# A change to a kernel

A Trainium2 kernel in raw Bass. Each change is traced through the code before it is run; then its result is given, and at the end why.

## The inputs

From the reference program:

~~~python
D_MODEL = 1024
BATCH = 1
SEQ = 256
DEPTH = 2
N_MIXERS = 2
N_RWKV_LAYERS = (DEPTH + 1) // 2
N_GMLP_LAYERS = DEPTH // 2
N_MEM = 256
RWKV_HEAD = 64
RWKV_HEADS = D_MODEL // RWKV_HEAD
LORA_DECAY = 64
LORA_AAA = 64
LORA_GATE = 160
GN_EPS = 64e-5
GMLP_CHUNK = 128
GMLP_WIDTH = 2 * D_MODEL
GMLP_GROUP_DIM = 128
GMLP_GROUPS = GMLP_WIDTH // GMLP_GROUP_DIM
XATTN_HEADS = 4
XATTN_HEAD_DIM = D_MODEL // XATTN_HEADS
D_FF = 2816
RMS_EPS = 1e-6
N_A_LAYERS = DEPTH // 2
N_B_LAYERS = DEPTH - N_A_LAYERS
A_HEADS = 8
A_KEY_DIM = 128
A_VAL_DIM = D_MODEL // A_HEADS
A_FORGET_DIM = A_HEADS * A_KEY_DIM
A_VAL_WIDTH = A_HEADS * A_VAL_DIM
A_IN_WIDTH = 2 * A_FORGET_DIM + 2 * A_VAL_WIDTH
A_CHUNK = 64
B_WINDOWS = (128, 512, 2048)
B_DILATIONS = (1, 4, 16)
B_GROUPS = 3
B_HEADS = 16
B_HEAD_DIM = D_MODEL // B_HEADS
B_QKV_WIDTH = B_GROUPS * B_HEADS * B_HEAD_DIM
B_BLOCK = 128
NUM_BUCKETS = 32
MAX_DISTANCE = 2048
EPS = 1e-6
_drawn_inputs = setup_inputs
def setup_inputs(seed=0):
    out = dict(first_inputs(seed))
    for name, value in second_inputs(seed + 1).items():
        if name != "x":
            out[name + "_2"] = value
    return out
def setup_inputs(seed=0):
    import zlib
    import numpy as np
    out = dict(_drawn_inputs(seed))
    spreads = {}
    factors = {'mem_norm': 4.624,
     'xattn_norm': 7.285,
     'rwkv_w1': 3.633,
     'rwkv_w2': 3.595,
     'rwkv_k_k': 2.846,
     'rwkv_ln_b': 6.795,
     'gmlp_v_norm': 5.664,
     'k_gain_2': 4.108,
     'b_q_gain_2': 3.857}
    for name, (base, spread) in spreads.items():
        noise = np.random.default_rng([zlib.crc32(name.encode()), seed]).standard_normal(out[name].shape)
        drawn = base * np.exp(spread * noise) if base else spread * noise
        out[name] = __import__('jax').numpy.asarray(drawn.astype(out[name].dtype))
    for name, factor in factors.items():
        out[name] = (out[name] * factor).astype(out[name].dtype)
    return out
~~~

## The kernel

This version passes the check below. Parts that the changes do not touch are left out, as marked.

~~~python
from contextlib import ExitStack
import math
import numpy as np
import concourse.bass as bass
from concourse import mybir
F32 = mybir.dt.float32
F32R = mybir.dt.float32r
I32 = mybir.dt.int32
ALU = mybir.AluOpType
ACT = mybir.ActivationFunctionType
AX = mybir.AxisListType
P = 128
T = 256
D = 1024
NC = D // P
F = 2816
FC = F // P
RING = 4
WIDE = FC // 2
EPS = 1e-6
KB = 1024
class Steps:
    def __init__(self, sem, counts):
        self.sem, self.counts, self.n = sem, counts, 0
    def done(self, ins, label):
        ins.then_inc(self.sem, 1)
        self.n += 1
        self.counts[label] = self.n
    def wait(self, eng, label):
        eng.wait_ge(self.sem, self.counts.get(label, 1))
class Stage:
    def __init__(self, name, tiles, per_tile, width):
        self.name, self.tiles, self.per_tile, self.width = name, tiles, per_tile, width
        self.slabs = tiles * per_tile
        self.iters = self.slabs // RING
        assert self.slabs % RING == 0
def pack_columns(names_and_widths):
    at, out = 0, {}
# ... lines 39 to 50 left out
COL, N_COLS = pack_columns(VECTORS)
# ... lines 52 to 54 left out
GROUPS = 3
# ... lines 56 to 93 left out
def plan(blocks):
    st = []
    for b in blocks:
        if b.startswith("ffn"):
            st.append(Stage(f"ffn_in{b[3]}", 2 * FC, 1, 8))
            st.append(Stage(f"ffn_out{b[3]}", NC, 2, WIDE))
# ... lines 100 to 117 left out
    for s in st:
        if s.name not in seen:
            seen.add(s.name)
            out.append(s)
    base, row = 0, {8: 0, WIDE: 0}
    for s in out:
        s.base, s.row = base, row[s.width]
# ... lines 125 to 131 left out
GAIN_OF = {"ffn0": "ffn1_norm0", "rwkv": "mix_norm0", "xattn0": "xattn_norm0", "ffn1": "ffn2_norm0",
# ... lines 133 to 136 left out
def run(eng, stage, body, between=None):
    if between:
        assert stage.iters == 2
        body(0, stage.width)
        between()
        body(1, stage.ahead)
        return
    full = stage.iters if stage.ahead == stage.width else stage.iters - 1
    if full > 1:
        with eng.Fori(0, full) as i:
            body(i, stage.width)
    elif full == 1:
        body(0, stage.width)
    if full < stage.iters:
        body(stage.iters - 1, stage.ahead)
def bcast(ap, n):
    return ap.unsqueeze(1).broadcast_to([P, n, ap.shape[-1]])
class Resources:
    def __init__(self, nc, ctx, io, counts):
# ... lines 156 to 158 left out
        def sem(name):
            return ctx.enter_context(nc.semaphore(name))
        self.raw = sb("raw", [P, RING, WIDE * P])
        self.hi = sb("hi", [P, RING, WIDE * P], F32R)
        self.lo = sb("lo", [P, RING, WIDE * P], F32R)
        self.X = sb("X", [P, NC, T])
# ... lines 165 to 172 left out
        self.base = -(-nc.sbuf_base // 64) * 64
        self.room = nc.sbuf_usable_end - self.base
        self.arena = sb("arena", [P, (self.room - 128) // 4])
        self.limit = self.room - 128
        self.Hh = self.at("Hh", 0, [P, NC, T], F32R)
        self.Hl = self.at("Hl", 8 * KB, [P, NC, T], F32R)
        self.memk = self.at("memk", 16 * KB, [P, NC, T])
        self.memv = self.at("memv", 24 * KB, [P, 2, D])
        self.Kh = self.at("Kh", 16 * KB, [P, NC, T], F32R)
        self.Kl = self.at("Kl", 24 * KB, [P, NC, T], F32R)
        self.RKV = self.at("RKV", 84 * KB, [P, T])
        self.gate = self.at("gate", 32 * KB, [P, 2, T])
        self.sgate = self.at("sgate", 34 * KB, [P, 2, T])
# ... lines 186 to 193 stand in the diff
        self.hi_ready = sem("hi_ready")
        self.lo_ready = sem("lo_ready")
        self.slab_used = sem("slab_used")
        self.banks_freed = sem("banks_freed")
        self.h_hi, self.h_lo = sem("h_hi_ready"), sem("h_lo_ready")
        self.kv_hi, self.kv_lo = sem("kv_hi_ready"), sem("kv_lo_ready")
        self.sq_ready, self.sq_added = sem("square_ready"), sem("square_added")
        self.ss_ready, self.std_ready, self.rstd_ready = sem("sumsq_ready"), sem("std_ready"), sem("rstd_ready")
        self.gate_scaled, self.silu_done = sem("gate_scaled"), sem("silu_done")
        self.a_ready, self.ah_ready, self.al_ready = sem("a_ready"), sem("ah_ready"), sem("al_ready")
        self.gelu_done = sem("gelu_done")
        self.proj_act = sem("projection_activated")
        self.loaded = sem("small_loads")
        self.masks_loaded = sem("masks_loaded")
# ... lines 208 to 213 stand in the diff
        self.out_stored = sem("out_stored")
        self.pe_done = Steps(sem("mixer_products"), counts.setdefault("mixer_products", {}))
        self.act_done = Steps(sem("mixer_activations"), counts.setdefault("mixer_activations", {}))
        self.dve_done = Steps(sem("mixer_vectors"), counts.setdefault("mixer_vectors", {}))
        self.pool_done = Steps(sem("mixer_pool"), counts.setdefault("mixer_pool", {}))
        self.loads_before = 0
    def at(self, name, offset, shape, dt=F32):
        size = 4 * int(np.prod(shape[1:]))
        assert offset + size <= self.limit, (name, offset, size, self.limit)
        return self.nc.alloc_sbuf_tensor_at(name, shape, dt, offset=self.base + offset)
    def mask(self, name, n=1):
        i = MASKS.index(name)
# ... lines 226 to 230 left out
class Shared:
# ... lines 232 to 238 left out
    def act_hi(self, act, s, q, width, turn):
# ... lines 240 to 243 left out
        if not (isinstance(s, int) and s < RING):
            act.wait_ge(k.slab_used, s - (RING - 1))
        act.activation(k.hi[:, q, :w], k.raw[:, q, :w], ACT.Copy).then_inc(k.hi_ready, 1)
    def dve_lo(self, dve, s, q, width):
# ... lines 248 to 252 left out
        dve.tensor_tensor(k.lo[:, q, :w], k.raw[:, q, :w], k.hi[:, q, :w].bitcast(F32),
                          ALU.subtract).then_inc(k.lo_ready, 1)
    def sp_stage(self, sp, st):
        k = self.k
        src, w = (k.io["w8"], 8 * P) if st.width == 8 else (k.io["w11"], WIDE * P)
        def body(i, shift):
            for q in range(RING):
                s = st.base + RING * i + q
                if not (isinstance(s, int) and s < RING):
                    sp.wait_ge(k.lo_ready, s - (RING - 1))
                sp.dma_start(k.raw[:, q, :w], src[bass.ds(st.row + shift + RING * i + q, 1), :, :].rearrange(
                    "a p w -> p (a w)")).then_inc(k.landed[q], 16)
        if st.name == "gmlp_uv":
            half = st.iters // 2
            with sp.Fori(0, half) as i:
                body(i, RING * half)
            with sp.Fori(half, st.iters) as i:
                body(i, -RING * half)
            return
        first = 1 if st.base == 0 else 0
        if first:
            body(0, 0)
        if st.iters - first > 1:
            with sp.Fori(first, st.iters) as i:
                body(i, 0)
        elif st.iters > first:
            body(first, 0)
# ... lines 280 to 282 left out
    def pe_slab(self, pe, s, bank, moving, ready=None, chunks=range(NC), first=True, whole=True, spare=3):
        k, q = self.k, s % RING
        pe.wait_ge(k.lo_ready, s + 1)
        pe.wait_ge(k.banks_freed, RING + s + 1 - spare)
        out = bank[:, :T]
        for kc in chunks:
# ... lines 289 to 291 left out
            wh, wl = (w[:, q, kc * P:(kc + 1) * P] for w in (k.hi, k.lo))
            last = kc == NC - 1
            pe.matmul(out, wh, xh, start=first and kc == 0, stop=False)
            pe.matmul(out, wh, xl, start=False, stop=False)
            mm = pe.matmul(out, wl, xh, start=False, stop=last)
        if whole:
            mm.then_inc(k.slab_used, 1)
    def pe_keep_awake(self, pe, n, weights, moving=None):
        still = self.k.mask("identity", 2).rearrange("p a t -> p (a t)")
        for _ in range(n):
            pe.matmul(self.k.bank[5][:, :T], weights, still if moving is None else moving, start=True, stop=True)
    def keys_hi(self, act, c):
        k = self.k
        act.activation(k.Kh[:, c, :], k.X[:, c, :], ACT.Copy, scale=k.v1("kv_norm", c)).then_inc(k.kv_hi, 1)
    def keys_lo(self, dve, c):
        k = self.k
        dve.wait_ge(k.kv_hi, c + 1)
        dve.scalar_tensor_tensor(k.Kl[:, c, :], k.X[:, c, :], k.v1("kv_norm", c), k.Kh[:, c, :].bitcast(F32),
                                 ALU.mult, ALU.subtract).then_inc(k.kv_lo, 1)
    def act_stage(self, act, st, follow=None, between=None, split_first=False):
        k = self.k
        def body(i, ahead):
            for q in range(RING):
                if follow and not split_first:
                    follow(i, q)
                self.act_hi(act, st.base + RING * i + q + RING, q, ahead, st.base // RING + i + 1)
                if follow and split_first:
                    follow(i, q)
        run(act, st, body, between)
    def pe_stage(self, pe, st, moving, ready, between=None, after_first=None, late=False, rest=False, chunks_first=False, pair=False):
        k = self.k
        def first_pair(middle):
            for chunks in (range(st.width - 1), range(st.width - 1, st.width)):
                if chunks.start and middle:
                    middle()
                for q in range(2):
                    s, last = st.base + q, chunks.stop == st.width
                    if not last:
                        pe.wait_ge(k.lo_ready, s + 1)
                        pe.wait_ge(k.banks_freed, s + 1)
                    for kc in chunks:
                        ready(0, kc)
                        xh, xl = moving(0, kc)
                        wh, wl = (w[:, q, kc * P:(kc + 1) * P] for w in (k.hi, k.lo))
                        pe.matmul(k.bank[q][:, :T], wh, xh, start=kc == 0, stop=False)
                        pe.matmul(k.bank[q][:, :T], wh, xl, start=False, stop=False)
                        mm = pe.matmul(k.bank[q][:, :T], wl, xh, start=False, stop=last)
                    if last:
                        mm.then_inc(k.slab_used, 1)
        def body(i, skip=0, parted=False):
            for q in range(skip, RING):
                s, kg = st.base + RING * i + q, q % st.per_tile
                pe.wait_ge(k.lo_ready, s + 1)
                if kg == 0:
                    pe.wait_ge(k.banks_freed, s + 1)
                out = k.bank[q - kg][:, :T]
                for kc in range(st.width):
                    if q < st.per_tile:
                        ready(kg, kc)
                    xh, xl = moving(kg, kc)
                    wh, wl = (w[:, q, kc * P:(kc + 1) * P] for w in (k.hi, k.lo))
                    first, last = kg == kc == 0, kg == st.per_tile - 1 and kc == st.width - 1
                    pe.matmul(out, wh, xh, start=first, stop=False)
                    if parted and q == RING - 1 and kc == 3:
                        for cols in (slice(0, T - 64), slice(T - 64, T)):
                            pe.matmul(out[:, cols], wh, xl[:, cols], start=False, stop=False)
                    else:
                        pe.matmul(out, wh, xl, start=False, stop=False)
                    mm = pe.matmul(out, wl, xh, start=False, stop=last)
                mm.then_inc(k.slab_used, 1)
        def by_chunks():
            for kc in range(st.width):
                ready(0, kc)
                for q in range(RING):
                    if kc == 0:
                        pe.wait_ge(k.lo_ready, st.base + q + 1)
                        pe.wait_ge(k.banks_freed, st.base + q + 1)
                    xh, xl = moving(0, kc)
                    wh, wl = (w[:, q, kc * P:(kc + 1) * P] for w in (k.hi, k.lo))
                    pe.matmul(k.bank[q][:, :T], wh, xh, start=kc == 0, stop=False)
                    pe.matmul(k.bank[q][:, :T], wh, xl, start=False, stop=False)
                    mm = pe.matmul(k.bank[q][:, :T], wl, xh, start=False, stop=kc == st.width - 1)
                    if kc == st.width - 1:
                        mm.then_inc(k.slab_used, 1)
        if between:
            assert st.iters == 2
            body(0)
            between()
            body(1)
        elif chunks_first:
            by_chunks()
            with pe.Fori(1, st.iters) as i:
                body(i)
        elif rest:
            with pe.Fori(1, st.iters) as i:
                body(i)
        elif after_first:
            first_pair(None if late else after_first)
            if pair:
                return
            body(0, 2, parted=True)
            if late:
                after_first()
                self.pe_keep_awake(pe, 9, k.ones)
                body(1, parted=True)
            with pe.Fori(2 if late else 1, st.iters) as i:
                body(i)
        else:
# ... lines 400 to 405 stand in the diff
    def pe_stage_h(self, pe, st, after_first=None, late=False, rest=False, pair=False):
        k, n = self.k, self.split_n["pe"] - NC
        self.pe_stage(pe, st, lambda kg, kc: (k.Hh[:, kc, :], k.Hl[:, kc, :]),
                      lambda kg, kc: pe.wait_ge(k.h_lo, n + kc + 1), after_first=after_first, late=late, rest=rest, pair=pair)
    def dve_project(self, dve, st, dest, scaled=True, before=None, between=None):
        k = self.k
        if scaled:
            dve.wait_ge(k.rstd_ready, self.norm_n["dve"])
        def body(i, ahead):
            for q in range(RING):
                s = st.base + RING * i + q
                dve.wait_ge(k.slab_used, s + 1)
                if before:
                    before(i, q)
                if scaled:
                    ins = dve.tensor_tensor(dest(i, q), k.bank[q][:, :T], k.R[:], ALU.mult)
                else:
                    ins = dve.tensor_copy(dest(i, q), k.bank[q][:, :T])
                ins.then_inc(k.banks_freed, 1)
                self.dve_lo(dve, s + RING, q, ahead)
        run(dve, st, body, between)
    def prep(self, eng, e, src, gain, c, split=True, square=True, wait=None):
        k = self.k
        ns, nq = self.split_n[e] + c, self.square_n[e] + c
        if e == "act":
            if wait:
                wait(c)
            if split:
                eng.activation(k.Hh[:, c, :], src[:, c, :], ACT.Copy, scale=k.v1(gain, c)).then_inc(k.h_hi, 1)
# ... lines 435 to 438 left out
        else:
            if split:
                eng.wait_ge(k.h_hi, ns + 1)
                eng.scalar_tensor_tensor(k.Hl[:, c, :], src[:, c, :], k.v1(gain, c),
                                         k.Hh[:, c, :].bitcast(F32), ALU.mult, ALU.subtract).then_inc(k.h_lo, 1)
            if square:
# ... lines 445 to 449 left out
                else:
                    eng.wait_ge(k.sq_added, nq)
                    ins = eng.tensor_tensor(k.SQSUM[:], k.SQSUM[:], k.SQ[:, c % 2, :], ALU.add)
                ins.then_inc(k.sq_added, 1)
    def prep_all(self, eng, e, src, gain, split=True, square=True, wait=None):
        for c in range(NC):
            self.prep(eng, e, src, gain, c, split, square, wait)
# ... lines 457 to 460 left out
    def act_resid(self, act, st, gain, keys=False):
        k, split = self.k, gain not in UNSPLIT
        for c in range(NC):
            if c == NC - 1 and gain == "mix_norm0":
                act.preload_act_table_set("natural_log_exp_and_others")
            s = st.base + c * st.per_tile
            if st.per_tile == 1:
                self.act_hi(act, s + RING, s % RING, st.width if s + RING < st.base + st.slabs else st.ahead, s // RING + 1)
            if gain:
                self.prep(act, "act", k.X, gain, c, split,
                          wait=lambda _: act.wait_ge(k.banks_freed, RING + s + st.per_tile))
            if keys and c:
                self.keys_hi(act, c - 1)
            for kg in range(st.per_tile if st.per_tile > 1 else 0):
                w = st.width if s + kg + RING < st.base + st.slabs else st.ahead
                self.act_hi(act, s + kg + RING, (s + kg) % RING, w, (s + kg) // RING + 1)
        if gain:
# ... lines 478 to 484 stand in the diff
            dve.wait_ge(k.banks_freed, RING + st.base + (c + 1) * st.per_tile)
            self.prep(dve, "dve", k.X, gain, c, split)
# ... lines 487 to 492 stand in the diff
                prepare(c - 1)
            if gain and (c == NC - 1 or not late):
                prepare(c)
            if keys and c:
                self.keys_lo(dve, c - 1)
            for kg in range(st.per_tile):
                w = st.width if s + kg + RING < st.base + st.slabs else st.ahead
                self.dve_lo(dve, s + kg + RING, (s + kg) % RING, w)
        if gain:
            self.prepped("dve", split)
    def norm(self, eng, e, then=None):
        k, n = self.k, self.norm_n[e]
# ... lines 505 to 525 left out
            eng.activation(k.STD[:], k.bank[4][:, :T], ACT.Ln, bias=k.col(C_EPS), scale=1.0 / D).then_inc(k.std_ready, 1)
            eng.wait_ge(k.std_ready, n + 1)
            eng.activation(k.R[:], k.STD[:], ACT.Exp, scale=-0.5).then_inc(k.rstd_ready, 1)
        self.norm_n[e] += 1
class FeedForward:
    def __init__(self, sh, name, order, nxt, keys_next=False, keys_now=False):
        self.sh, self.k, self.n, self.next_gain = sh, sh.k, order, nxt
        self.keys_next, self.keys_now = keys_next, keys_now
        self.st_in, self.st_out = sh.stage[f"ffn_in{name[3]}"], sh.stage[f"ffn_out{name[3]}"]
    def pe(self, pe):
        sh, k = self.sh, self.k
        if self.n == 0:
            pe.wait_ge(k.x_loaded[0], 16)
# ... lines 539 to 547 stand in the diff
        if self.keys_now:
            sh.keys_hi(act, NC - 1)
        def body(i, ahead):
            for j in range(2):
                m, s = 2 * i + j, st.base + RING * i + 2 * j
                g = FC * self.n + m
                turn = st.base // RING + i + 1
                act.wait_ge(k.gate_scaled, g + 1)
                act.wait_ge(k.a_ready, g + 1)
                act.activation(k.sgate[:, j, :], k.gate[:, j, :], ACT.Silu).then_inc(k.silu_done, 1)
                sh.act_hi(act, s + RING, 2 * j, ahead, turn)
                sh.act_hi(act, s + 1 + RING, 2 * j + 1, ahead, turn)
                act.wait_ge(k.a_ready, g + 3)
                act.activation(k.Ah[:, bass.ds(m, 1), :].rearrange("p a t -> p (a t)"), k.act32[:, j, :],
                               ACT.Copy).then_inc(k.ah_ready, 1)
        run(act, st, body)
        sh.act_resid(act, self.st_out, self.next_gain, self.keys_next)
    def dve(self, dve):
        sh, k, st = self.sh, self.k, self.st_in
# ... lines 567 to 571 left out
        def body(i, ahead):
            for j in range(2):
                m, s = 2 * i + j, st.base + RING * i + 2 * j
                g = FC * self.n + m
                dve.wait_ge(k.slab_used, s + 1)
                dve.wait_ge(k.silu_done, g + 1)
                dve.tensor_tensor(k.gate[:, j, :], k.bank[2 * j][:, :T], k.R[:], ALU.mult).then_inc(k.gate_scaled, 1)
                sh.dve_lo(dve, s + RING, 2 * j, ahead)
                dve.wait_ge(k.slab_used, s + 2)
                dve.wait_ge(k.a_ready, g + 1)
                dve.tensor_tensor(k.up[:, j, :], k.bank[2 * j + 1][:, :T], k.R[:], ALU.mult).then_inc(k.banks_freed, 2)
                dve.wait_ge(k.silu_done, g + 3)
                dve.wait_ge(k.banks_freed, RING + s + 2)
                dve.wait_ge(k.al_ready, g + 1)
                dve.tensor_tensor(k.act32[:, j, :], k.sgate[:, j, :], k.up[:, j, :], ALU.mult).then_inc(k.a_ready, 1)
                sh.dve_lo(dve, s + 1 + RING, 2 * j + 1, ahead)
                dve.wait_ge(k.ah_ready, g + 1)
                dve.wait_ge(k.a_ready, g + 3)
                dve.tensor_tensor(k.Al[:, bass.ds(m, 1), :].rearrange("p a t -> p (a t)"), k.act32[:, j, :],
# ... lines 591 to 597 stand in the diff
        k = sh.k
        self.M = k.at("mem_x", 88 * KB, [P, NC, T])
        self.VT = k.at("mem_vt", k.A0 + 8 * KB, [P, NC, T])
    def pe_half(self, pe, i):
        sh, k, n = self.sh, self.k, self.sh.split_n["pe"]
        s, half = i // 2, i % 2
        sh.pe_slab(pe, self.st.base + s, k.bank[s], lambda kc: (k.Hh[:, kc, :], k.Hl[:, kc, :]),
                   (lambda kc: pe.wait_ge(k.h_lo, n + kc + 1)) if s == 0 else None, chunks=range(4 * half, 4 * half + 4),
                   first=half == 0, whole=half == 1, spare=RING)
    def pe_rest(self, pe):
        sh = self.sh
        sh.split_n["pe"] += NC
        sh.pe_stage_h(pe, self.st, rest=True)
    def pe_values(self, pe):
        k = self.k
        for b in range(4):
            pe.wait_ge(k.banks_freed, RING + self.st.base + NC + 2 * b + 2)
# ... lines 615 to 629 left out
        st = self.st
        self.sh.act_hi(act, st.base + s + RING, s % RING, st.width if s + RING < st.slabs else st.ahead, (st.base + s) // RING + 1)
    def dve_slab(self, dve, s):
        sh, k, st = self.sh, self.k, self.st
        at, q = st.base + s, s % RING
# ... lines 635 to 637 left out
        dve.wait_ge(k.slab_used, at + 1)
        dve.tensor_tensor(out, k.bank[q][:, :T], k.R[:], ALU.mult).then_inc(k.banks_freed, 1)
# ... lines 640 to 647 left out
class CrossAttention:
    HEADS, DH = 4, 256
    def __init__(self, sh, name, nxt):
        self.sh, self.k, self.name, self.next_gain = sh, sh.k, name, nxt
        self.sq, self.so = sh.stage[f"{name}_q"], sh.stage[f"{name}_o"]
        k = sh.k
        a, n = k.A0, name
# ... lines 655 to 659 left out
        self.st = k.at(n + "st", a + 32 * KB, [P, 4, 4, 2])
    def pe(self, pe):
        sh, k, n = self.sh, self.k, self.name
        sh.pe_first_stage(pe, self.sq)
        def scores(h):
            pe.wait_ge(k.banks_freed, RING + self.sq.base + 2 * h + 2)
# ... lines 666 to 702 left out
        sh.pe_stage(pe, self.so, lambda kg, kc: (self.Oh[:, kc, :], self.Ol[:, kc, :]),
                    lambda kg, kc: k.dve_done.wait(pe, f"{n}.ol{kc // 2}"))
    def act(self, act):
        sh, k, n = self.sh, self.k, self.name
# ... lines 707 to 728 left out
        sh.act_resid(act, self.so, self.next_gain)
    def dve(self, dve):
        sh, k, n = self.sh, self.k, self.name
        sh.norm(dve, "dve")
        sh.dve_project(dve, self.sq, lambda i, q: self.Q[:, bass.ds(RING * i + q, 1), :].rearrange("p a t -> p (a t)"))
        def maximum(h):
            k.pe_done.wait(dve, f"{n}.s{h}")
            src = k.bank[4 + h % 2][:].rearrange("p (b m) -> p b m", b=2)
            k.dve_done.done(dve.tensor_reduce(self.st[:, h, 0, :], src, AX.X, ALU.max), f"{n}.max{h}")
# ... lines 738 to 757 left out
        sh.dve_resid(dve, self.so, 1.0, self.next_gain)
class GatedMlp:
    G = 16
    def __init__(self, sh, name, nxt):
        self.sh, self.k, self.next_gain = sh, sh.k, nxt
        self.uv, self.so = sh.stage["gmlp_uv"], sh.stage["gmlp_o"]
        k, a = sh.k, sh.k.A0
# ... lines 765 to 778 left out
    def pe(self, pe):
        sh, k, G = self.sh, self.k, self.G
        sh.pe_first_stage(pe, self.uv, pair=True)
        def slab(s):
            sh.pe_slab(pe, self.uv.base + s, k.bank[s % RING], lambda kc: (k.Hh[:, kc, :], k.Hl[:, kc, :]), spare=RING)
        def square_sum():
            k.dve_done.wait(pe, f"g.add{G - 1}")
# ... lines 786 to 818 left out
        sh.pe_stage(pe, self.so, lambda kg, kc: (self.Gh[:, 8 * kg + kc, :], self.Gl[:, 8 * kg + kc, :]),
                    lambda kg, kc: k.dve_done.wait(pe, f"g.gl{(8 * kg + kc) // 2}"))
    def act(self, act):
        sh, k, st, G = self.sh, self.k, self.uv, self.G
# ... lines 823 to 828 left out
        def gelu(s):
            act.wait_ge(k.banks_freed, RING + st.base + s + 1)
            act.activation(self.VU[:, s, :], self.TMP[:, s % RING, :], ACT.Gelu_apprx_tanh).then_inc(k.gelu_done, 1)
        def square(s):
            act.wait_ge(k.gelu_done, RING + s + 1)
            if s >= 2:
                k.dve_done.wait(act, f"g.add{s - 2}")
# ... lines 836 to 864 left out
        sh.act_resid(act, self.so, self.next_gain)
    PRODUCTS = {6 + b if b < 6 else 2 * b + 1: (b,) for b in range(8)}
    def dve(self, dve):
        sh, k, st, G = self.sh, self.k, self.uv, self.G
        sh.norm(dve, "dve")
        dve.wait_ge(k.rstd_ready, sh.norm_n["dve"])
        def slab(s):
            dve.wait_ge(k.slab_used, st.base + s + 1)
            dve.wait_ge(k.gelu_done, s + 1)
            dve.tensor_tensor(self.TMP[:, s % RING, :], k.bank[s % RING][:, :T], k.R[:], ALU.mult).then_inc(k.banks_freed, 1)
            sh.dve_lo(dve, st.base + s + RING, s % RING, 8)
        def add(s):
            k.act_done.wait(dve, f"g.sq{s}")
            if s:
                k.dve_done.wait(dve, f"g.add{s - 1}")
                ins = dve.tensor_tensor(self.SS[:], self.SS[:], self.SQ[:, s % 2, :], ALU.add)
            else:
                ins = dve.tensor_copy(self.SS[:], self.SQ[:, 0, :])
            k.dve_done.done(ins, f"g.add{s}")
# ... lines 884 to 886 left out
        def mixed(b):
# ... lines 888 to 893 left out
            k.dve_done.done(dve.tensor_tensor(tmp, ps, bs, ALU.add), f"g.sv{b}")
# ... lines 895 to 903 left out
        for s in range(G):
            slab(s)
            if s:
                add(s - 1)
# ... lines 908 to 910 left out
        add(G - 1)
# ... lines 912 to 927 left out
        sh.dve_resid(dve, self.so, 1.0, self.next_gain)
class FinalNorm:
    def __init__(self, sh, name, nxt):
        self.sh, self.k, self.next_gain = sh, sh.k, nxt
# ... lines 932 to 934 left out
    def act(self, act):
        k = self.k
        self.sh.norm(act, "act")
        self.sh.prep_all(act, "act", k.X, self.next_gain, wait=lambda c: act.wait_ge(k.x_scaled, c + 1))
    def dve(self, dve):
# ... lines 940 to 942 left out
        for c in range(NC):
            dve.scalar_tensor_tensor(k.X[:, c, :], k.X[:, c, :], k.v1("final_norm", c), k.R[:],
                                     ALU.mult, ALU.mult).then_inc(k.x_scaled, 1)
        dve.wait_ge(k.x_scaled, NC)
        self.sh.prep_all(dve, "dve", k.X, self.next_gain)
class Hgrn2:
    H = 8
    def __init__(self, sh, name, nxt):
        self.sh, self.k, self.next_gain = sh, sh.k, nxt
        k, a = sh.k, sh.k.A0
# ... lines 953 to 984 left out
    def pe(self, pe):
        sh, k, H = self.sh, self.k, self.H
# ... lines 987 to 990 left out
        def gram(n):
# ... lines 992 to 1005 left out
            for b in range(self.quarters(n)):
# ... lines 1007 to 1010 left out
                elif n == 2:
                    pe.wait_ge(k.banks_freed, RING + g + NC)
# ... lines 1013 to 1018 left out
        def turn_values():
            pe.wait_ge(k.banks_freed, RING + g)
# ... lines 1021 to 1032 left out
        last = len(self.STEPS) - 1
        for n in range(1, last + 1):
# ... lines 1035 to 1041 left out
        for b in range(4):
            bank = k.bank[4 + b]
            k.dve_done.wait(pe, f"h.take{last}.{b}")
# ... lines 1045 to 1055 left out
        sh.pe_stage(pe, sh.stage["hgrn_o"], lambda kg, kc: (self.Oh[:, kc, :], self.Ol[:, kc, :]),
                    lambda kg, kc: k.dve_done.wait(pe, f"h.ol{kc // 2}"), chunks_first=True)
    def act(self, act):
        sh, k, H = self.sh, self.k, self.H
# ... lines 1060 to 1064 left out
        st = sh.stage["hgrn_q"]
        def silu(i, q):
            act.wait_ge(k.banks_freed, RING + st.base + RING * i + q + 1)
# ... lines 1068 to 1089 left out
        sh.act_stage(act, st, silu, split_first=True)
        sh.act_stage(act, sh.stage["hgrn_f"])
        act.wait_ge(k.banks_freed, RING + sh.stage["hgrn_f"].base + NC)
# ... lines 1093 to 1117 left out
        act.wait_ge(k.banks_freed, RING + sh.stage["hgrn_g"].base + NC)
# ... lines 1119 to 1137 left out
        sh.act_resid(act, sh.stage["hgrn_o"], self.next_gain)
    def dve(self, dve):
        sh, k, H, C = self.sh, self.k, self.H, self.C
# ... lines 1141 to 1149 left out
        d(dve.tensor_tensor(C[:, 4, :], C[:, 2, :], C[:, 3, :], ALU.add), "h.lbs")
# ... lines 1151 to 1190 left out
        def slab(x, dst, j):
            s = sh.stage[f"hgrn_{x}"].base + j
            dve.wait_ge(k.slab_used, s + 1)
            dve.tensor_tensor(dst[:, j, :], k.bank[s % RING][:, :T], k.R[:], ALU.mult).then_inc(k.banks_freed, 1)
            sh.dve_lo(dve, s + RING, s % RING, 8)
        def add_up(h):
            k.act_done.wait(dve, f"h.lnf{h}")
            for half in range(2):
                sl = slice(half * P, (half + 1) * P)
                k.dve_done.done(dve.tensor_tensor_scan(self.CUM[:, h, sl], k.ones, self.LV[1][:, h, sl], 0.0,
                                                       ALU.mult, ALU.add), f"h.cum{h}.{half}")
# ... lines 1202 to 1227 left out
        last = len(self.STEPS) - 1
        for n in range(2, last - 1):
# ... lines 1230 to 1232 left out
        multiply(last)
        for n in range(last - 2, last + 1):
# ... lines 1235 to 1255 left out
        sh.dve_resid(dve, sh.stage["hgrn_o"], 1.0, self.next_gain)
class Dilated:
    FIRST, ORDER = (tuple((x, g) for x in order for g in range(GROUPS)) for order in ("kqv", "qkv"))
    def __init__(self, sh, name, nxt):
        self.sh, self.k, self.next_gain = sh, sh.k, nxt
        k, a = sh.k, sh.k.A0
        nc = k.nc
        self.base = sh.stage["dil_k0"].base
# ... lines 1264 to 1272 left out
        self.st = k.at("dst", a + 37 * KB, [P, 4, 2, 2])
# ... lines 1274 to 1305 left out
    def sp(self, sp):
        sh, k = self.sh, self.k
        for c in range(NC):
            for x, g in self.order(c):
                s = self.slab(c, x, g)
                sp.wait_ge(k.lo_ready, s - (RING - 1))
                sh.sp_slab(sp, s % RING, sh.stage[f"dil_{x}{g}"].row + c)
    def pe(self, pe):
        sh, k = self.sh, self.k
# ... lines 1315 to 1350 left out
        s, last = self.so.base, NC - 1
        early, late = range(last - 2), range(last - 2, last - 1)
        sh.pe_slab(pe, s, k.bank[0], moving, ready, chunks=early, whole=False)
        self.pe_scores(pe, last, 0)
        for m in range(1, 3):
            sh.pe_slab(pe, s + m, k.bank[m], moving, chunks=early, whole=False)
        self.pe_values(pe, last)
        sh.pe_slab(pe, s + 3, k.bank[3], moving, chunks=early, whole=False, spare=RING)
        sh.pe_slab(pe, s, k.bank[0], moving, ready, chunks=late, first=False, whole=False)
        self.pe_transposes(pe, last, 1)
        for m in range(1, 4):
            sh.pe_slab(pe, s + m, k.bank[m], moving, chunks=late, first=False, whole=False, spare=RING)
        self.pe_transposes(pe, last, 0)
        self.pe_output(pe, last, 1)
        self.pe_output(pe, last, 0)
        for m in range(4):
            sh.pe_slab(pe, s + m, k.bank[m], moving, ready, chunks=range(last - 1, last), first=False, whole=False, spare=RING)
        for m in range(4):
            sh.pe_slab(pe, s + m, k.bank[m], moving, ready, chunks=range(last, NC), first=False, spare=RING)
# ... lines 1370 to 1380 left out
    def pe_values(self, pe, c):
        k = self.k
        k.dve_done.wait(pe, f"d.v{c}")
        k.dve_done.wait(pe, f"d.add{c}.1")
        if c == NC - 1:
            k.dve_done.wait(pe, f"d.ol{c - 1}")
        first, rest = (k.bank[b] for b in self.value_banks(c))
        for half in range(2):
            for g in range(GROUPS):
                j = GROUPS * half + g
                out = first[:, j * P:(j + 1) * P] if j < 4 else rest[:, (j - 4) * P:(j - 3) * P]
# ... lines 1392 to 1403 left out
    def pe_scores(self, pe, c, half):
# ... lines 1405 to 1414 left out
        queries, keys = (slice(0, P), slice(0, T)) if half else (slice(P, T), slice(0, P))
        for g in range(GROUPS):
            for e in range(2):
                f = slice(e * HEAD, (e + 1) * HEAD)
                ins = pe.matmul(self.score_bank(half, e, g), self.Q[z][f, g, queries], self.K[z][f, g, keys],
# ... lines 1420 to 1444 left out
    def act(self, act):
        sh, k = self.sh, self.k
# ... lines 1447 to 1488 left out
        last = NC - 1
        self.act_exp(act, last, 1)
        self.act_values(act, last)
        self.act_exp(act, last, 0)
        self.act_probabilities(act, last, 1)
        self.act_probabilities(act, last, 0)
        self.act_heads(act, last)
        sh.act_resid(act, self.so, self.next_gain)
    def act_load(self, act, c):
        k = self.k
        if c >= 2:
            k.dve_done.wait(act, f"d.add{c - 2}.0")
# ... lines 1501 to 1503 left out
    def act_squares(self, act, c, g):
        k = self.k
        act.wait_ge(k.banks_freed, RING + self.slab(c, "q", g) + 1)
# ... lines 1507 to 1524 left out
        k.act_done.done(act.activation(r, r, ACT.Exp, scale=-0.5), f"d.rq{c}")
    def act_values(self, act, c):
        k = self.k
        k.pe_done.wait(act, f"d.vt{c}")
        first, rest = (k.bank[b] for b in self.value_banks(c))
        flat = self.VT[:].rearrange("p h g f -> p (h g f)")
        k.act_done.done(act.activation(flat[:, :512], first[:], ACT.Copy), f"d.vt{c}")
# ... lines 1532 to 1540 left out
        k, at = self.k, self.block(half, 0, 0)
# ... lines 1542 to 1554 left out
    def dve(self, dve):
        sh, k = self.sh, self.k
        d = lambda ins, label: k.dve_done.done(ins, label)
        kg, qg = (k.vec[:, COL[n]:COL[n] + GROUPS] for n in ("k_gain", "q_gain"))
        d(dve.scalar_tensor_tensor(self.GG[:], kg, HEAD ** -0.5, qg, ALU.mult, ALU.mult), "d.gg")
        for c in range(NC):
            z = c % 2
            for i, (x, g) in enumerate(self.order(c)):
# ... lines 1563 to 1565 left out
                dve.wait_ge(k.slab_used, s + 1)
# ... lines 1567 to 1573 left out
                ins.then_inc(k.banks_freed, 1)
                if g == GROUPS - 1:
                    dve.wait_ge(k.banks_freed, RING + s + 1)
# ... lines 1577 to 1592 left out
        last = NC - 1
        self.dve_bias(dve, last, 0)
        self.dve_normalize(dve, last, 1)
        self.dve_normalize(dve, last, 0)
        self.dve_heads(dve, last)
        sh.dve_resid(dve, self.so, 1.0, self.next_gain)
# ... lines 1599 to 1604 left out
    def dve_bias(self, dve, c, half):
# ... lines 1606 to 1610 left out
        for g in range(GROUPS):
            for e in range(2):
# ... lines 1613 to 1616 left out
                label = f"d.wide{c}" if half and g < 2 else f"d.add{c}.{half}"
                k.dve_done.done(dve.scalar_tensor_tensor(out, self.score_bank(half, e, g), R[:, g, e:e + 1], bias,
                                                         ALU.mult, ALU.add), label)
        k.dve_done.wait(dve, f"d.add{c}.{half}")
# ... lines 1621 to 1638 left out
class Rwkv7:
# ... lines 1640 to 1644 left out
    def __init__(self, sh, name, nxt):
        self.sh, self.k, self.next_gain = sh, sh.k, nxt
        k = sh.k
        self.st = {x: sh.stage[f"rwkv_{x}"] for x in "rkvo"}
# ... lines 1649 to 1655 left out
        self.R, self.K, self.V, self.SIG, self.A, self.G = (big(n, kb) for n, kb in
            (("R", 72), ("K", 80), ("V", 48), ("SIG", 88), ("A", 96), ("G", 56)))
# ... lines 1658 to 1704 left out
    def pe(self, pe):
        sh, k, st = self.sh, self.k, self.st
        sh.norm(pe, "pe")
        sh.pe_keep_awake(pe, 9, k.ones)
        def project(x, between=None):
            hi, lo = self.split[x]
            sh.pe_stage(pe, st[x], lambda kg, kc: (hi[:, kc, :], lo[:, kc, :]),
                        lambda kg, kc: k.dve_done.wait(pe, f"r.rlo{kc}" if x == "r" else f"r.{x}lo"), between,
# ... lines 1713 to 1724 left out
        for x, bank, cols in (("g", 7, slice(0, P)), ("h", 4, slice(P, 2 * P))):
# ... lines 1726 to 1756 left out
        hi, lo = self.split["k"]
        for s in range(NC):
            sh.pe_slab(pe, st["k"].base + s, k.bank[s % RING], lambda kc: (hi[:, kc, :], lo[:, kc, :]), spare=RING)
# ... lines 1760 to 1766 left out
        sh.pe_stage(pe, st["o"], lambda kg, kc: (self.Oh[:, kc, :], self.Ol[:, kc, :]),
                    lambda kg, kc: k.dve_done.wait(pe, f"r.ol{kc}"))
    def pe_round(self, pe, n):
# ... lines 1770 to 1783 left out
        first = ("v0", "rb", "g1", "l", "v1", "t1", "v2", "g2", "t2")
# ... lines 1785 to 1788 left out
        for step in first if n < 0 else second if n == 0 else other:
            if step in steps:
                steps[step]()
    def pe_values(self, pe, n):
        k, sh, base = self.k, self.sh, self.st["v"].base
        hi, lo = self.split["v"]
        def part(s, half):
# ... lines 1796 to 1808 left out
            chunks = range(NC) if half is None else range(4 * half, 4 * half + 4)
            sh.pe_slab(pe, base + s, k.bank[self.VALUE_BANKS[s]], lambda kc: (hi[:, kc, :], lo[:, kc, :]), chunks=chunks,
                       first=half != 1, whole=half != 0, spare=2 if s == 2 else RING)
# ... lines 1812 to 1817 left out
        k, sh, c = self.k, self.sh, NC - 1
# ... lines 1819 to 1866 left out
    def pe_before(self, pe, c):
        k, z, AR = self.k, c % 2, self.ar(c)
        def l():
# ... lines 1870 to 1872 left out
            elif c:
                k.dve_done.wait(pe, "r.max2")
                k.dve_done.wait(pe, "r.g2b0")
                pe.wait_ge(k.banks_freed, RING + self.st["v"].base + 5)
# ... lines 1877 to 1891 left out
        def g1():
            if c == 0:
                pe.wait_ge(k.banks_freed, RING + self.st["v"].base)
            elif c == 1:
                pe.wait_ge(k.banks_freed, RING + self.st["v"].base + 6)
# ... lines 1897 to 1903 left out
        def t1():
            if c >= 2:
                k.dve_done.wait(pe, f"r.ys{c - 2}")
            elif c:
                k.act_done.wait(pe, "r.t10")
                pe.wait_ge(k.banks_freed, RING + self.st["v"].base + 8)
            else:
                pe.wait_ge(k.banks_freed, RING + self.st["v"].base + 1)
# ... lines 1912 to 1915 left out
        def t2():
            if c >= 2:
                k.dve_done.wait(pe, f"r.ht{c - 2}")
            elif c:
                k.act_done.wait(pe, "r.t20")
                pe.wait_ge(k.banks_freed, RING + self.st["v"].base + 7)
# ... lines 1922 to 1938 left out
    def pe_invert(self, pe, c):
# ... lines 1940 to 1943 left out
        for lv in range(1, self.LEVELS + 1):
            def product(out, left, right):
                return pe.matmul(out, left, right, start=True, stop=True, skip_group_check=True)
            def e(lv=lv):
                if lv == 1:
                    if c == 0:
                        pe.wait_ge(k.banks_freed, RING + self.st["v"].base + 3)
# ... lines 1951 to 1974 left out
    def pe_after(self, pe, c):
# ... lines 1976 to 1978 left out
        half_of = {0: (0, 0), 1: (0, 2), 2: (1, 1)}
# ... lines 1980 to 2007 left out
        def gt():
# ... lines 2009 to 2011 left out
            for j in (1, 2):
                hf, n = half_of[j]
# ... lines 2014 to 2017 left out
        def u_():
# ... lines 2019 to 2022 left out
            for j in range(3):
                hf, n = half_of[j]
# ... lines 2025 to 2069 left out
    def act(self, act):
        sh, k, st = self.sh, self.k, self.st
# ... lines 2072 to 2080 left out
        def split(x, src):
            for half in range(2):
                sl = slice(4 * half, 4 * half + 4)
                k.dve_done.wait(act, f"r.x{x}{half}")
                d(act.activation(self.split[x][0][:, sl, :], src[:, sl, :], ACT.Copy), f"r.{x}hi{half}")
# ... lines 2086 to 2096 left out
        for n in range(12):
# ... lines 2098 to 2104 left out
            else:
                dst, b = (self.SIG, "w0") if kind == "w" else (self.A, "a0")
# ... lines 2107 to 2111 left out
        for s in range(NC):
            self.act_high(act, "k", s)
            if s == 1:
                act.wait_ge(k.banks_freed, RING + st["k"].base + 1)
# ... lines 2116 to 2130 left out
        sh.act_resid(act, st["o"], self.next_gain)
    def act_keys(self, act, p):
# ... lines 2133 to 2138 left out
        d(act.activation(self.TA[:], self.A[:, p, :], ACT.Identity, bias=self.OMA[:, p:p + 1], scale=k.v1("k_a", p)), f"r.ta{p}")
        d(act.activation(self.NA[:], self.A[:, p, :], ACT.Copy, scale=-1.0), f"r.na{p}")
    def act_high(self, act, x, s):
        base = self.st[x].base
# ... lines 2143 to 2163 left out
        after, before, pre, post = 0 <= a < NC, 0 <= b < NC, p < NC, 0 <= o < NC
# ... lines 2165 to 2235 left out
    def dve(self, dve):
        sh, k, st = self.sh, self.k, self.st
# ... lines 2238 to 2244 left out
        def mixed(x, j, dst):
            for c in range(NC):
                d(dve.scalar_tensor_tensor(dst[:, c, :], self.DX[:, c, :], k.v1(f"mu{j}", c), self.H[:, c, :], ALU.mult, ALU.add),
                  f"r.x{x}{c // 4}")
        def hidden(c):
            d(dve.scalar_tensor_tensor(self.H[:, c, :], k.X[:, c, :], k.v1("mix_norm0", c), k.R[:], ALU.mult, ALU.mult), f"r.h{c}")
# ... lines 2251 to 2254 left out
        def first_mixed(c):
            k.dve_done.wait(dve, f"r.dx{c}")
            d(dve.scalar_tensor_tensor(self.XR[:, c, :], self.DX[:, c, :], k.v1("mu0", c), self.H[:, c, :], ALU.mult, ALU.add), f"r.xr{c}")
# ... lines 2258 to 2261 left out
        def low(x, src):
            for half in range(2):
                sl = slice(4 * half, 4 * half + 4)
                k.act_done.wait(dve, f"r.{x}hi{half}")
                d(dve.tensor_tensor(self.split[x][1][:, sl, :], src[:, sl, :], self.split[x][0][:, sl, :].bitcast(F32), ALU.subtract), f"r.{x}lo")
# ... lines 2267 to 2282 left out
        d(dve.tensor_scalar(self.OMA[:], k_a, -1.0, 1.0, ALU.mult, ALU.add), "r.oma")
        k.act_done.wait(dve, "r.l27")
        keys = [self.dve_keys(dve, p) for p in range(2)]
# ... lines 2286 to 2301 left out
    def dve_round(self, dve, n):
# ... lines 2303 to 2327 left out
        first = ("max", "g1a", "g1b", "v0", "l", "w0", "kn", "v1", "w1", "g2a", "g2b", "v2", "w2")
# ... lines 2329 to 2343 left out
    def dve_slab(self, dve, x, s):
        k = self.k
        dve.wait_ge(k.slab_used, self.st[x].base + s + 1)
        bank, out = (s % RING, self.K) if x == "k" else (self.VALUE_BANKS[s], self.V)
        dve.tensor_copy(out[:, s, :], k.bank[bank][:, :T]).then_inc(k.banks_freed, 1)
# ... lines 2349 to 2408 left out
    def dve_invert(self, dve, c):
# ... lines 2410 to 2414 left out
        for lv in range(1, self.LEVELS + 1):
# ... lines 2416 to 2422 left out
            def cc(lv=lv, b=b):
                def add(t, us, s, ps, label):
# ... lines 2425 to 2468 left out
        sh, k, st = self.sh, self.k, self.st
# ... lines 2470 to 2534 left out
def make_blocks(sh, blocks):
    out, n_ffn = [], 0
    flow = [b for b in blocks if b != "mem"]
    for n, b in enumerate(flow):
        nxt = flow[n + 1] if n + 1 < len(flow) else None
        gain = "final_norm" if nxt == "final" else GAIN_OF.get(nxt)
# ... lines 2541 to 2547 left out
def program(nc, io, blocks, counts):
    with ExitStack() as ctx:
        k = Resources(nc, ctx, io, counts)
        sh = Shared(k, blocks)
        first = GAIN_OF[[b for b in blocks if b != "mem"][0]]
        st0 = sh.stages[0]
        memory = Memory(sh) if "mem" in blocks else None
        sh.memory = memory
        body = make_blocks(sh, blocks)
# ... lines 2557 to 2559 left out
        def _(sp):
            for half in range(2):
                sl = slice(NC // 2 * half, NC // 2 * (half + 1))
                sp.dma_start(k.X[:, sl, :], io["x"][:, sl, :]).then_inc(k.x_loaded[half], 16)
# ... lines 2564 to 2577 left out
            sp.wait_ge(k.banks_freed, RING + sh.n_slabs)
            for c in range(0, NC, 2):
                sp.dma_start(io["out"][:, c:c + 2, :], k.X[:, c:c + 2, :]).then_inc(k.out_stored, 16)
# ... lines 2581 to 2607 left out
        def _(dve):
            dve.sem_inc(k.banks_freed, RING)
            dve.sem_inc(k.silu_done, 2)
            dve.sem_inc(k.a_ready, 2)
            dve.sem_inc(k.al_ready, 2)
# ... lines 2613 to 2685 left out
    for st in plan(blocks)[0]:
# ... lines 2687 to 2722 left out
~~~

## The check

Each version is built for the chip and then run in the instruction-level simulator with its race detector on. The run must end, and the outputs must be finite and agree with the reference within bounds. A version can fail by a data race, a semaphore race, a deadlock, NaN or inf, wrong values, a read of memory that it has not written, or a refusal by the build. The simulator fills memory that was never written with NaN and refuses most reads of bytes that still belong to an earlier tile. The race detector takes semaphore waits and drains, with what follows from them, as order. Queue order serves between TensorE's matmuls and transposes, except in the row-tile case below; on another engine it does not order a compute instruction's write after an earlier compute instruction's read, whatever the distance. It also counts as data races, when nothing orders them, two engines on one PSUM bank and 32-partition quadrant, reads included; two matmuls from different row tiles of one tiling mode into one bank and quadrant; and two Pool instructions in which different Q7 cores both read or both write the same 16 partitions, the cores being counted from each operand's start partition. A wait on an engine's compute instruction covers its earlier compute instructions. Most reads of SBUF or PSUM bytes last written under another tensor's name are refused, padding included.

## Change 1, to the kernel above

~~~diff
--- before.py
+++ after.py
@@ -186,8 +186,8 @@
         self.up = self.at("up", 36 * KB, [P, 2, T])
         self.act32 = self.at("act32", 38 * KB, [P, 2, T])
         self.A0 = 40 * KB
-        self.Ah = self.at("Ah", self.A0, [P, FC, T], F32R)
-        self.Al = self.at("Al", self.A0 + 22 * KB, [P, FC, T], F32R)
+        self.A = self.at("A", self.A0, [P, 2, FC, T], F32R)
+        self.Ah, self.Al = self.A[:, 0, :, :], self.A[:, 1, :, :]
         self.bank = [ctx.enter_context(nc.psum_tensor(f"bank{b}", [P, 512], F32)) for b in range(8)]
         self.ident, self.ones, self.head_ones = self.mask("identity"), self.mask("ones"), self.mask("head_ones")
         self.landed = [sem(f"slab_landed{q}") for q in range(RING)]
@@ -208,6 +208,7 @@
         self.x_loaded = [sem(f"x_half{h}_loaded") for h in range(2)]
         self.mem_loaded = [sem(f"mem_half{h}_loaded") for h in range(2)]
         self.x_scaled = sem("x_scaled")
+        self.x_half_added = sem("x_half_added")
         self.mixer_loads = sem("mixer_loads")
         self.mixer_stores = sem("mixer_stores")
         self.pair_loaded = [sem(f"pair_loaded{q}") for q in range(2)]
@@ -400,6 +401,30 @@
             body(0, parted=True)
             with pe.Fori(1, st.iters) as i:
                 body(i)
+    def pe_out_merged(self, pe, st, done):
+        k = self.k
+        def body(i, wait=False):
+            for q in range(RING):
+                s, kg = st.base + RING * i + q, q % 2
+                pe.wait_ge(k.lo_ready, s + 1)
+                if kg == 0:
+                    pe.wait_ge(k.banks_freed, s + 1)
+                out = k.bank[q - kg]
+                for kc in range(WIDE):
+                    if wait and q < 2:
+                        pe.wait_ge(k.al_ready, done + WIDE * kg + kc + 1)
+                    f = WIDE * kg + kc
+                    wh, wl = (w[:, q, kc * P:(kc + 1) * P] for w in (k.hi, k.lo))
+                    first, last = f == 0, f == FC - 1
+                    if last:
+                        pe.matmul(out[:, :T], wl, k.Ah[:, f, :], start=False, stop=False)
+                    mm = pe.matmul(out[:], wh, k.A[:, :, f, :], start=first, stop=last)
+                    if not last:
+                        mm = pe.matmul(out[:, :T], wl, k.Ah[:, f, :], start=False, stop=False)
+                mm.then_inc(k.slab_used, 1)
+        body(0, wait=True)
+        with pe.Fori(1, st.iters) as i:
+            body(i)
     def pe_first_stage(self, pe, st, late=False, pair=False):
         self.split_n["pe"] += NC
         self.pe_stage_h(pe, st, lambda: self.norm(pe, "pe"), late, pair=pair)
@@ -478,7 +503,7 @@
             self.prepped("act", split)
             if gain != "mix_norm0":
                 act.preload_act_table(ACT.Sqrt)
-    def dve_resid(self, dve, st, coef, gain, keys=False):
+    def dve_resid(self, dve, st, coef, gain, keys=False, half_of=None):
         k, split = self.k, gain not in UNSPLIT
         late = st.per_tile == 1
         def prepare(c):
@@ -487,6 +512,10 @@
         for c in range(NC):
             s = st.base + c * st.per_tile
             dve.wait_ge(k.slab_used, s + st.per_tile)
+            if half_of is not None:
+                dve.scalar_tensor_tensor(k.X[:, c, :], k.bank[s % RING][:, T:], coef, k.X[:, c, :],
+                                         ALU.mult, ALU.add).then_inc(k.x_half_added, 1)
+                dve.wait_ge(k.x_half_added, NC * half_of + c + 1)
             dve.scalar_tensor_tensor(k.X[:, c, :], k.bank[s % RING][:, :T], coef, k.X[:, c, :],
                                      ALU.mult, ALU.add).then_inc(k.banks_freed, st.per_tile)
             if gain and late and c:
@@ -539,9 +568,7 @@
             sh.pe_keep_awake(pe, 5, k.X[:, 0, :P], k.X[:, 1, :])
         sh.pe_first_stage(pe, self.st_in, late=self.n == 0)
         done = 2 + FC * self.n
-        sh.pe_stage(pe, self.st_out,
-                    lambda kg, kc: (k.Ah[:, kg * WIDE + kc, :], k.Al[:, kg * WIDE + kc, :]),
-                    lambda kg, kc: pe.wait_ge(k.al_ready, done + WIDE * kg + kc + 1))
+        sh.pe_out_merged(pe, self.st_out, done)
     def act(self, act):
         sh, k, st = self.sh, self.k, self.st_in
         sh.norm(act, "act", ACT.Silu)
@@ -591,7 +618,7 @@
                                   k.Ah[:, bass.ds(m, 1), :].rearrange("p a t -> p (a t)").bitcast(F32),
                                   ALU.subtract).then_inc(k.al_ready, 1)
         run(dve, st, body)
-        sh.dve_resid(dve, self.st_out, 0.5, self.next_gain, self.keys_next)
+        sh.dve_resid(dve, self.st_out, 0.5, self.next_gain, self.keys_next, half_of=self.n)
 class Memory:
     def __init__(self, sh):
         self.sh, self.k, self.st = sh, sh.k, sh.stage["mem_kv"]
~~~

### Trace

1. The hunks, in order.
- Hunk 1: `Ah` and `Al` stop being two tensors at `A0` and `A0 + 22 KB`. They become views `A[:, 0]` and `A[:, 1]` of one F32R tensor `A` of shape `[P, 2, FC, T]`.
- Hunk 2: new semaphore `x_half_added`.
- Hunk 3: new `pe_out_merged`. It writes `k.bank[q - kg]` over all 512 columns with `wh` and over `[:, :T]` with `wl`. It uses `lo_ready`, `banks_freed`, `al_ready` and `slab_used`.
- Hunk 4: `dve_resid` gains `half_of`.
- Hunk 5: one more DVE op adds `bank[:, T:]` into `X[:, c, :]`, increments `x_half_added` and waits on it.
- Hunk 6: `FeedForward.pe` calls `pe_out_merged` in place of `pe_stage`.
- Hunk 7: `FeedForward.dve` passes `half_of=self.n`.

2. Layout. `A` takes 4·2·22·256 = 45056 bytes = 44 KiB, from 40 to 84 KiB. `A[:, 0]` covers 40 to 62 KiB and `A[:, 1]` covers 62 to 84 KiB, exactly the old `Ah` and `Al` ranges. `RKV` starts at 84 KB, so nothing grows.

3. Names. Who writes `A` before PE reads it? ScalarE writes `k.Ah[:, bass.ds(m, 1), :]` and VectorE writes `k.Al[:, bass.ds(m, 1), :]` for m = 0..21, both now under the name `A`. Every chunk f is written in each feed-forward before its `al_ready` increment. The read of `Ah` in the `Al` subtraction follows `dve.wait_ge(k.ah_ready, g + 1)`. The two engines write disjoint halves. The views are access patterns sliced a second time, here with `bass.ds(m, 1)`; `k.ident` and `k.ones` come from `self.mask(...)`, whose body is partly left out. The register offset is m·256 elements along the row, added to 5632 for `Al`, and stays inside `A`.

4. Legality of `pe.matmul(out[:], wh, k.A[:, :, f, :], ...)`. The moving operand is `[128, 2, 256]` with a step of 22·256 = 5632 elements between the halves. The Trainium skill's "SBUF — State Buffer" states that later dims are element steps along the partition, held in 16 bits, with 32768 refused. 5632 fits, and the step lies inside the row of 11264 elements, so both blocks sit in the same partition of `A`. The output is `[128, 512]` fp32, 2 KiB, one bank, which is the limit for one matmul. Both operands are F32R. The element counts agree at 512 each; whether the builder demands equal dimension structure between `[2, 256]` and `[512]` is not printed.

5. Arithmetic per tile. Columns 0..255 receive `wh·Ah` from the wide matmul and `wl·Ah` from the narrow one. Columns 256..511 receive `wh·Al`. The old code summed the same three products in one half. The indices match: f = 11·kg + kc, and the weight columns are `kc * P:(kc + 1) * P` of slot q.

6. Written-bits. For f = 0 `last` is false, so the first matmul issued is the wide one with `start=True`. The Trainium skill's "PSUM — Partial Sum Buffer" states that such a matmul clears the bits of the whole bank and sets those of the columns it writes. All 512 columns are set, and the narrow matmul that follows accumulates. For f = 1..20 both accumulate. For f = 21 the narrow one is issued first, then the wide one with `stop=True`, so the group closes on a matmul covering all 512 columns and none follows it. No second `start` lands in that bank before the next tile. `mm` is the last matmul issued in each slab: the narrow one for kg = 0 and the wide one for kg = 1. The same page states that matmuls complete in program order, so `slab_used` covers the whole slab.

7. Loop counts. `ffn_out` has 8·2 = 16 slabs and 4 iterations. `body(0, wait=True)` handles q = 0..3: bank 0 for q = 0, 1 (tile 0) and bank 2 for q = 2, 3 (tile 1). `Fori(1, 4)` covers tiles 2 to 7. On the DVE side s = base + 2c. Every stage has a slab count divisible by 4, so `s % RING` is 0, 2, 0, 2, matching the banks. `slab_used` still rises once per slab, 16 times.

8. Removed waits. The old `ready` waited `al_ready >= done + 11·kg + kc + 1` for q < 2. The new code keeps these in the first trip only. With `al_ready` preloaded by 2 and n = 0, the values run from 3 to 24, and 24 is the count after chunk 21. Later trips come after that wait in PE's stream, so they are covered. `al_ready` follows the DVE wait on `ah_ready`, which orders `Ah` too. The old call also ran `body(0, parted=True)`, which only split one matmul into column ranges and carried no wait. The lines of that `else` branch just above `body(0, parted=True)` are not printed.

9. The new upper halves of banks 0 and 2. Is anything live in columns 256..511 when PE overwrites them? The wait is `banks_freed >= s + 1`. For c = 0, with the preload of 4, this needs the release of slab base − 4, the `up` op that adds 2 after the `gate` op read bank 0 on the same engine; a wait on an engine's compute instruction covers its earlier compute instructions. For c = 1 it needs base + 3, the release of the last pair, which covers bank 2. Other printed uses of banks 0 to 3 take `[:, :T]`. `value_banks` and `score_bank` are left out, but they belong to other blocks. Every feed-forward passes through `ffn_in` on those banks first, and its outputs depend on the previous block's finished `X`.

10. New DVE op. It reads `bank[:, T:]` after `dve.wait_ge(k.slab_used, s + st.per_tile)`, with one PSUM input and one SBUF input, which is legal. It reads and writes `X[:, c, :]`, and so does the next op. `dve.wait_ge(k.x_half_added, NC * half_of + c + 1)` orders the two: n = 0 gives 1..8, n = 1 gives 9..16, and so on. Only this op increments the semaphore, 8 times per feed-forward, and each wait names the newest count. This needs `self.n` to count feed-forwards in order; the assignment in `make_blocks` is left out, but `g = FC * self.n + m` on cumulative semaphores requires the same order.

11. Earlier accesses to `X[:, c]`. ScalarE's `Hh` read in `prep` and DVE's `Hl` read come before `h_lo`, which PE waits on in `ffn_in`, and `slab_used` carries that order back to DVE. The new op sits behind the same wait the old writer had, so `keys_hi` and `keys_lo` reads see no earlier writer than before.

12. Release of the bank. The second op increments `banks_freed` by 2 and comes after the wait on the first, so both reads are done. For c = 2, PE waits for base + 5, and tile 0's release gives base + 6. ScalarE's `prep` waits `RING + s + 2`, after both additions. The result is X + 0.5·upper + 0.5·lower, the same sum.

13. Weighing. No certain fault was found. The riskiest new access is PE's write over all 512 columns of banks 0 and 2 against the DVE read of `bank[:, T:]`. It is closed by the `x_half_added` wait ahead of the `banks_freed` increment, together with `pe.wait_ge(k.banks_freed, s + 1)`. The remaining doubt is the builder's handling of the `[2, 256]` moving operand and of mixed widths within one group. The version is expected to pass.

Verdict before the run: it passes the check (chance of passing: 80 in 100).

### Result

The version passed the check. It also gave the right result on a Trainium2 chip.

## Why change 1 passed

A near version read memory that it had not written, or went out of bounds:

~~~text
RuntimeError: Attempt to read data for sbuf tensor Ahl_62 (id: 32) accessed memory that's potentially conflicting with
  - Ah_60 (line 225, 
~~~

From that version to this one:

~~~diff
--- before.py
+++ after.py
@@ -187,7 +187,6 @@
         self.act32 = self.at("act32", 38 * KB, [P, 2, T])
         self.A0 = 40 * KB
-        self.Ah = self.at("Ah", self.A0, [P, FC, T], F32R)
-        self.Al = self.at("Al", self.A0 + 22 * KB, [P, FC, T], F32R)
-        self.Ahl = self.at("Ahl", self.A0, [P, 2, FC, T], F32R)
+        self.A = self.at("A", self.A0, [P, 2, FC, T], F32R)
+        self.Ah, self.Al = self.A[:, 0, :, :], self.A[:, 1, :, :]
         self.bank = [ctx.enter_context(nc.psum_tensor(f"bank{b}", [P, 512], F32)) for b in range(8)]
         self.ident, self.ones, self.head_ones = self.mask("identity"), self.mask("ones"), self.mask("head_ones")
@@ -418,6 +417,9 @@
                     wh, wl = (w[:, q, kc * P:(kc + 1) * P] for w in (k.hi, k.lo))
                     first, last = f == 0, f == FC - 1
-                    pe.matmul(out[:], wh, k.Ahl[:, :, f, :], start=first, stop=last)
-                    mm = pe.matmul(out[:, :T], wl, k.Ah[:, f, :], start=False, stop=last)
+                    if last:
+                        pe.matmul(out[:, :T], wl, k.Ah[:, f, :], start=False, stop=False)
+                    mm = pe.matmul(out[:], wh, k.A[:, :, f, :], start=first, stop=last)
+                    if not last:
+                        mm = pe.matmul(out[:, :T], wl, k.Ah[:, f, :], start=False, stop=False)
                 mm.then_inc(k.slab_used, 1)
         body(0, wait=True)
~~~

The riskiest place is the new wide matmul, whose moving operand `k.A[:, :, f, :]` spans the bytes of both halves in one access pattern. The deciding rule comes from the check: most reads of SBUF or PSUM bytes last written under another tensor's name are refused.

The near version kept `Ah` and `Al` as tensors and laid a third, `self.at("Ahl", self.A0, [P, 2, FC, T], F32R)`, over the same 44 KiB. ScalarE wrote under `Ah`, VectorE under `Al`, and nothing wrote under `Ahl`. The message names the pair: a read of `Ahl_62` conflicting with `Ah_60`. The reader is `pe.matmul(out[:], wh, k.Ahl[:, :, f, :], ...)`. The bytes and the `al_ready` waits were the same; no chip run of that version is shown. The reordering in the second hunk, which moves the wide matmul to the end at f = 21, leaves the reader's name alone, so it cannot remove this refusal; what the old order would have done is not shown.

The line that keeps this version right is `self.Ah, self.Al = self.A[:, 0, :, :], self.A[:, 1, :, :]`. Both writers and both matmul reads now go under `A`, and each of the 22 chunks is written before its `pe.wait_ge(k.al_ready, done + WIDE * kg + kc + 1)` lets PE read it. Before the change, PE read `Ah` and `Al` only under the names they were written with. The chip run confirms the values.

The trace in hindsight. Step 3 decided it: both writers now write under `A`. Step 8 is false on one point: no line of the `else` branch is missing, since `else:` is line 399 and the hunk prints line 400, `body(0, parted=True)`. Its words "carried no wait" fit only the column split, as `body` itself holds the waits. Its conclusion stands.

The result settles step 4's doubt about the `[2, 256]` moving operand against a 512-column output, and step 13's doubt about mixed widths in one group: both built and ran. Step 9 argued around the left-out `value_banks` and `score_bank`. Step 10 inferred the order of `self.n` from `g = FC * self.n + m`, since its assignment in `make_blocks` is left out. Step 13 ranked the PSUM release as the riskiest access, while the near version broke on the name.

To carry over. When one matmul operand is widened to span two adjacent SBUF buffers, check that the writers write those bytes under the same tensor name the operand reads. Views of one allocation pass the simulator's check on names; most reads through a third tensor laid over the two, of bytes last written under those two names, are refused.
